# A change to a kernel

A Trainium2 kernel in raw Bass. Each change is traced through the code before it is run; then its result is given, and at the end why.

## The inputs

From the reference program:

~~~python
D_MODEL = 1024
BATCH = 1
SEQ = 512
DEPTH = 2
GRID_W = 64
CTX_LEN = 256
N_MIXERS = 2
N_HEADS = 16
HEAD_DIM = D_MODEL // N_HEADS
NA_KH = 8
NA_KW = 16
SWA_KV_HEADS = 4
SWA_GROUP = N_HEADS // SWA_KV_HEADS
SWA_WINDOW = 128
SWA_BLOCK = 128
D_FF = 4 * D_MODEL
ROPE_BASE = 10000.0
NORM_EPS = 1e-6
NEG_INF = -1e30
N_NA_LAYERS = (DEPTH + 1) // 2
N_SWA_LAYERS = DEPTH // 2
EPS = 1e-6
DA_HEADS = 8
DA_QK_DIM = 64
DA_V_DIM = 2 * DA_QK_DIM
DA_WIDTH = DA_HEADS * DA_V_DIM
Q_BLOCK = 128
ML_HEADS = 4
ML_QK_DIM = 128
ML_V_DIM = 256
ML_WIDTH = ML_HEADS * ML_V_DIM
ML_CHUNK = 128
CONV_WIDTH = 4
SG_GROUPS = 8
SG_CHUNK = 128
SG_WIDTH = 2 * D_MODEL
SG_GROUP_DIM = SG_WIDTH // SG_GROUPS
EVEN_SIZES = (
    DA_HEADS * 2 * DA_QK_DIM,
    DA_HEADS * 2 * DA_QK_DIM,
    DA_WIDTH,
    DA_WIDTH,
    2 * ML_HEADS * ML_QK_DIM,
    ML_WIDTH,
    ML_HEADS,
    ML_HEADS,
    ML_WIDTH,
    ML_WIDTH,
)
EVEN_IN = sum(EVEN_SIZES)
ODD_SIZES = (SG_WIDTH, SG_WIDTH, SG_WIDTH)
def setup_inputs(seed=0):
    out = dict(first_inputs(seed))
    for name, value in second_inputs(seed + 1).items():
        if name != "x":
            out[name + "_2"] = value
    return out
def setup_inputs(seed=0):
    import zlib
    import numpy as np
    out = dict(_drawn_inputs(seed))
    spreads = {}
    factors = {'g_mix': 8.0,
     'g_mlp': 2.837,
     'na_q_gain': 8.0,
     'na_k_gain': 8.0,
     'na_rpb': 8.0,
     'swa_q_gain': 8.0,
     'swa_k_gain': 8.0,
     'swa_sink': 8.0,
     'l0_b_igate_2': 64.0,
     'l0_conv_b_2': 28.59,
     'l0_lambda_q1_2': 18.622,
     'l0_lambda_k1_2': 3.608,
     'l0_lambda_q2_2': 3.496,
     'l0_lambda_k2_2': 200.0,
     'l1_sg_norm_g_2': 29.44,
     'l0_pre_g_2': 3.869,
     'l0_b_fgate_2': 3.567,
     'l0_da_head_g_2': 8.0,
     'l0_ml_head_g_2': 8.0,
     'l0_post_g_2': 6.79,
     'l1_pre_g_2': 4.105,
     'l1_b_spatial_2': 7.535,
     'l1_post_g_2': 7.058}
    for name, (base, spread) in spreads.items():
        noise = np.random.default_rng([zlib.crc32(name.encode()), seed]).standard_normal(out[name].shape)
        drawn = base * np.exp(spread * noise) if base else spread * noise
        out[name] = __import__('jax').numpy.asarray(drawn.astype(out[name].dtype))
    for name, factor in factors.items():
        out[name] = (out[name] * factor).astype(out[name].dtype)
    return out
~~~

## The kernel

This version passes the check below. Parts that the changes do not touch are left out, as marked.

~~~python
from contextlib import ExitStack
import numpy as np
import concourse.bass as bass
from concourse import mybir
ALU = mybir.AluOpType
ACT = mybir.ActivationFunctionType
F32 = mybir.dt.float32
F32R = mybir.dt.float32r
AX_X = mybir.AxisListType.X
P = 128
DM = 1024
KT = DM // P
LAT = 512
CTX = 256
TOK = LAT + CTX
HEADS = 16
DH = 64
PAIRS = HEADS // 2
# ... lines 19 to 53 left out
        self.sem, self.base = sem, CREDIT
    def plan(self, before=(), body=(), rounds=0, after=()):
# ... lines 56 to 60 left out
    def at(self, name, i=None, back=0):
        before, body, after = self.parts
        if name in before:
            return self.base + before.index(name) + 1
        if name in after:
            return self.base + len(before) + len(body) * self.rounds + after.index(name) + 1
        const = self.base + len(before) + body.index(name) + 1 - back * len(body)
        return i * len(body) + const
    def so_far(self, i=None):
        before, body, _ = self.parts
# ... lines 71 to 83 left out
        before, body, _ = self.parts
# ... lines 85 to 110 left out
def allocate(nc, ctx):
# ... lines 112 to 116 left out
    m.sem = sem
# ... lines 118 to 130 left out
    m.bank = ctx.enter_context(nc.psum_tensor("bank", [P, 8, 512], F32))
# ... lines 132 to 135 left out
    m.A, m.D, m.G, m.E = (Steps(sem(x)) for x in
                          ("scalar_steps", "vector_steps", "gpsimd_steps", "tensor_steps"))
# ... lines 138 to 162 left out
def prefetch_loop(sp, m, rounds, widths, last=0):
    k = len(widths)
    loads = [CHUNK] * 2 + widths[2:]
    def one_round(i, count):
        for u in range(count):
# ... lines 168 to 184 left out
        ins = eng.tensor_tensor(m.wl[:, s, w], m.raw[:, s, w], m.wh[:, s, w].bitcast(F32), ALU.subtract)
# ... lines 186 to 342 left out
        ins = eng.tensor_tensor(m.wl[:, s, w], m.raw[:, s, w], m.wh[:, s, w].bitcast(F32), ALU.subtract)
# ... lines 344 to 426 left out
def prologue(nc, m):
    A, D, E = m.A, m.D, m.E
    FIRST = 8
    with ExitStack() as ctx:
# ... lines 431 to 445 left out
        with nc.Block() as block:
# ... lines 447 to 494 left out
            def _(dve):
# ... lines 496 to 516 left out
                for n, (name, f) in enumerate((("q_na", DH ** -0.5), ("q_swa", DH ** -0.5),
# ... lines 518 to 544 left out
class Modulation:
# ... lines 546 to 553 left out
    def half(i, j):
        return (4 + 6 * i + j), 26 + 3 * i + (0, 0, 1, 2, 2, 1)[j], (0, 1, 0, 0, 1, 1)[j]
# ... lines 556 to 563 left out
        m, at = self.m, self.step
# ... lines 565 to 598 left out
def mlp_stage(nc, m, layer, tok, rstd, first, second):
# ... lines 600 to 602 left out
    with ExitStack() as ctx:
# ... lines 604 to 642 left out
        with nc.Block() as block:
            @block.sync
            def _(sp):
                if ada:
# ... lines 647 to 650 left out
                    def modulation(i, j):
                        h, chunk, part = ada.half(i, j)
# ... lines 653 to 811 left out
            def _(dve):
# ... lines 813 to 840 left out
                def modulation(i, j):
                    h, chunk, part = ada.half(i, j)
# ... lines 843 to 908 left out
class Attention:
    def __init__(self, sb, m, units, s_sb, sink=None, kn="kn", v_step="e_v"):
        self.m, self.units, self.s_sb, self.sink, self.kn, self.v_step = m, units, s_sb, sink, kn, v_step
        n = len(units)
        self.n = n
        self.per = n // len({u["head"] for u in units})
# ... lines 915 to 919 left out
        for u in range(n):
# ... lines 921 to 929 left out
            if u % self.per == self.per - 1:
                hd = u // self.per
                a += [f"yh{hd}"]
# ... lines 933 to 936 left out
    def near(self, u):
        return self.units[u]["near"]
    def max_names(self, u):
        return ([f"add{u}", f"ml{u}"] if self.near(u) else []) + [f"mc{u}", f"m{u}"] + (
            [f"mn{u}"] if self.sink is not None else [])
    def exp_names(self, u):
        return ([f"xa{u}"] if self.near(u) else []) + ([f"xs{u}"] if self.sink is not None else []) + [f"x{u}"]
    def norm_names(self, u):
        return ([f"sum{u}"] if self.near(u) else []) + [f"r{u}", f"n{u}"]
# ... lines 946 to 949 left out
    def soft(self, act, i, u):
# ... lines 951 to 954 left out
        if self.near(u):
            w = self.near(u)[1] - self.near(u)[0]
# ... lines 957 to 962 left out
    def act(self, act, i, banks, pt_copies, y_rows, yh, y_tok, between):
        m, A = self.m, self.m.A
        self.soft(act, i, 0)
        for u in range(self.n):
# ... lines 967 to 970 left out
            for dst, src in pt_copies(u, m.lin[banks.buffer(f"pt{u}")]):
# ... lines 972 to 975 left out
            if u % self.per == self.per - 1:
# ... lines 977 to 980 left out
                act.activation(yh(hd), m.lin[banks.buffer(f"y{hd}")][rows_, 0:y_tok], ACT.Copy).then_inc(
                    *A.mark(f"yh{hd}"))
    def maximum(self, dve, i, u, mask, ready):
        m, D = self.m, self.m.D
        bank, st = m.lin[2 + u % 2], self.stat[:, u, :]
# ... lines 986 to 988 left out
        near = self.near(u)
        if near:
            w = near[1] - near[0]
# ... lines 992 to 1005 left out
        elif near:
# ... lines 1007 to 1010 left out
    def normalise(self, dve, i, u):
# ... lines 1012 to 1014 left out
        w = self.near(u)[1] - self.near(u)[0] if self.near(u) else 0
# ... lines 1016 to 1026 left out
    def dve(self, dve, i, banks, mask, ready, y_rows, yh, yl, y_tok):
# ... lines 1028 to 1030 left out
        for u in range(self.n):
# ... lines 1032 to 1034 left out
            if u % self.per == self.per - 1:
                hd = u // self.per
                dve.wait_ge(m.A.sem, m.A.at(f"yh{hd}", i))
                own(dve, D, i)
                dve.tensor_tensor(yl(hd), m.lin[banks.buffer(f"y{hd}")][y_rows(hd), 0:y_tok],
                                  yh(hd).bitcast(F32), ALU.subtract).then_inc(*D.mark(f"e_y{hd}"))
    def scores(self, pe, i, u, query, keys):
# ... lines 1042 to 1045 left out
        bank, near = m.lin[2 + u % 2], self.near(u)
        if near:
            pe.matmul(bank[:, 0:near[1] - near[0]], query(u), keys(u, near[0], near[1]), start=True,
# ... lines 1049 to 1051 left out
    def pe(self, pe, i, banks, query, keys, weigh):
# ... lines 1053 to 1055 left out
        for u in range(self.n):
# ... lines 1057 to 1059 left out
            freed = banks.freed(f"pt{u}", i)
            if freed[0] is m.A.sem:
                pe.wait_ge(*freed)
            w = self.near(u)[1] - self.near(u)[0] if self.near(u) else 0
            cols = range(LAT - w, TOK, P)
            out = m.lin[banks.buffer(f"pt{u}")]
# ... lines 1066 to 1068 left out
            if u % self.per == self.per - 1:
                hd = u // self.per
                pe.wait_ge(m.A.sem, m.A.at(f"e_pt{u}", i))
                weigh(hd, m.lin[banks.buffer(f"y{hd}")]).then_inc(*m.E.mark(f"y{hd}"))
# ... lines 1073 to 1076 left out
        ins = dve.scalar_tensor_tensor(out=m.h[:, n, a:b], in0=m.lin[buffer][:, a:b],
                                       scalar=m.mod[:, layer, gate, n, w:w + 1], in1=m.h[:, n, a:b],
                                       op0=ALU.mult, op1=ALU.add)
# ... lines 1080 to 1082 left out
    def __init__(self, sem, base=0):
        self.sem, self.base = sem, base
    def at(self, n):
        return self.sem, self.base + n
class Linear:
    def __init__(self, m, banks, done, free):
        self.banks, self.done, self.free = [m.bank[:, b, :] for b in banks], done, free
        self.count = len(self.banks)
    def out(self, n):
        return self.banks[n % self.count]
    def ready(self, n):
        return self.done.at(n + 1)
    def before(self, n):
        return self.free[n % self.count].at(n // self.count)
    def read(self, n):
        return self.free[n % self.count].at(n // self.count + 1)
def na_stage(nc, m):
    A, D, E = m.A, m.D, m.E
    QK, NEAR = 3, 4
    with ExitStack() as ctx:
        sb = scratch(nc, ctx, m)
        v = sb("v", [P, 2, 6, 2 * P])
        yh, yl = sb("y_hi", [P, 4, TOK], F32R), sb("y_lo", [P, 4, TOK], F32R)
# ... lines 1106 to 1109 left out
        e = sb("e", [P, 2, LOC + CTX])
        pt = sb("pt", [P, 2, LOC + CTX])
# ... lines 1112 to 1115 left out
        after = Stats(m, (qkn[:, 0, 0, :], qkn[:, 0, 1, :]), qkn[:, 1, 0, :], m.rstd[:, :])
        def count(name):
            return Count(m.sem("na_" + name))
        chunk_in = [Count(m.first_in), count("chunk_in1")]
        chunk_hi, chunk_lo = Count(m.sem("na_chunk_hi"), -1), Count(m.sem("na_chunk_lo"), -1)
        bias_in, bias_last_in = count("bias_in"), count("bias_last_in")
        lin_done, lin_free = count("lin_done"), [count("lin_free0"), count("lin_free1")]
        squared, rstd_done, qk_done = count("squared"), count("rstd"), count("qk_normed")
        scored, turned, weighed, maxed, exped, copied, inverted, normed = (m.shared(n) for n in PER_UNIT)
        max_parts, summed = count("max_parts"), count("summed")
        y_high, set_free = count("y_high"), count("set_free")
# ... lines 1127 to 1140 left out
        for n, at in ((3, (1, 3)), (4, (7,)), (5, (9,)), (6, (12,)), (7, (14,)), (8, (17,)), (9, (19,)), (10, (22,)),
                      (11, (24,)), (12, (27,)), (13, (29,)), (14, (32, 33)), (15, (34, 36))):
# ... lines 1143 to 1162 left out
        use = {x: n for n, x in enumerate(order)}
# ... lines 1164 to 1170 left out
        def banks(G):
            return m.bank[:, 2 + 2 * (G % 3):4 + 2 * (G % 3), :]
        def half(hd):
            return slice(DH * hd, DH * hd + DH)
        WHOLE, UPPER, LOWER = slice(0, P), slice(0, DH), slice(DH, P)
# ... lines 1176 to 1186 left out
        with nc.Block() as block:
# ... lines 1188 to 1258 left out
            def _(act):
# ... lines 1260 to 1273 left out
                def rstd(i, p):
                    n = use["qk", i, summed_sq[p]]
                    act.wait_ge(*lin.ready(n))
                    act.activation(sq[:, p, :], lin.out(n), ACT.Ln, bias=m.misc[:, 0:1],
                                   scale=1.0 / DH).then_inc(lin.free[n % 2].sem)
# ... lines 1279 to 1295 left out
                def exps(G):
                    i, t = groups[G]
                    s, st = banks(G), stat[:, G % 2, :]
# ... lines 1299 to 1301 left out
                    if t < NEAR:
# ... lines 1303 to 1305 left out
                        for hd in range(2):
                            ins = act.activation(e[:, hd, LOC:LOC + CTX], s[:, hd, LOC:LOC + CTX], ACT.Exp,
                                                 bias=st[:, 4 + hd:5 + hd], accum_out=st[:, 10 + hd:11 + hd])
                    else:
                        for hd in range(2):
                            for c in range(2):
                                q = 2 * hd + c
                                ins = act.activation(e[:, hd, c * CTX:c * CTX + CTX],
                                                     s[:, hd, c * CTX:c * CTX + CTX], ACT.Exp,
                                                     bias=st[:, 4 + q:5 + q], accum_out=st[:, 8 + q:9 + q])
                    ins.then_inc(exped.sem)
                def copy(G):
# ... lines 1318 to 1321 left out
                    act.activation(pt[:, :, :], banks(G), ACT.Copy).then_inc(copied.sem)
                def high_y(G):
                    i, t = groups[G]
                    act.wait_ge(*weighed.at(G + 1))
                    if t < NEAR:
                        ins = act.activation(grid(yh[:, i % 4, 0:LAT])[:, :, 16 * t:16 * t + 16],
                                             columns_as_rows(banks(G)[:, 0, 0:P]), ACT.Copy)
                    else:
                        ins = act.activation(yh[:, i % 4, LAT:TOK], banks(G)[:, 0, 0:CTX], ACT.Copy)
                    ins.then_inc(y_high.sem)
# ... lines 1332 to 1377 left out
            def _(dve):
                def normalise_qk(i, p):
# ... lines 1380 to 1384 left out
                    else:
                        for x in range(2):
                            y, c = qk_part(i, p)[:, x, :], slice(x * CTX, x * CTX + CTX)
# ... lines 1388 to 1390 left out
                def maximum(G):
                    i, t = groups[G]
                    s, st = banks(G), stat[:, G % 2, :]
# ... lines 1394 to 1404 left out
                    dve.tensor_reduce(st[:, 2:4], s[:, :, LOC:LOC + CTX], AX_X, ALU.max, negate=True)
# ... lines 1406 to 1413 left out
                def normalise(G):
# ... lines 1415 to 1417 left out
                    if t < NEAR:
# ... lines 1419 to 1422 left out
                        for hd in range(2):
                            x = e[:, hd, local(t).start:LOC + CTX]
                            ins = dve.tensor_scalar(x, x, st[:, 12 + hd:13 + hd], None, ALU.mult)
                    else:
                        dve.reciprocal(st[:, 12:16], st[:, 8:12]).then_inc(inverted.sem)
                        dve.wait_ge(*inverted.at(G + 1))
                        for q in range(4):
                            x = e[:, q // 2, q % 2 * CTX:q % 2 * CTX + CTX]
                            ins = dve.tensor_scalar(x, x, st[:, 12 + q:13 + q], None, ALU.mult)
                    ins.then_inc(normed.sem)
                def low_y(G):
                    i, t = groups[G]
                    dve.wait_ge(*y_high.at(G + 1))
                    if t < NEAR:
                        hi, lo = (grid(y[:, i % 4, 0:LAT])[:, :, 16 * t:16 * t + 16] for y in (yh, yl))
                        o = columns_as_rows(banks(G)[:, 0, 0:P])
                    else:
                        hi, lo = (y[:, i % 4, LAT:TOK] for y in (yh, yl))
                        o = banks(G)[:, 0, 0:CTX]
                    dve.tensor_tensor(lo, o, hi.bitcast(F32), ALU.subtract).then_inc(set_free.sem)
                def gated(j, x):
# ... lines 1444 to 1446 left out
                    for u in range(3):
# ... lines 1448 to 1454 left out
                        else:
                            for k in (2 * x, 2 * x + 1):
                                ins = dve.scalar_tensor_tensor(
                                    out=m.h[:, k, LAT:TOK], in0=lin.out(n)[:, k % 2 * CTX:k % 2 * CTX + CTX],
# ... lines 1459 to 1499 left out
            def _(pe):
# ... lines 1501 to 1517 left out
                def qk(i, p):
# ... lines 1519 to 1525 left out
                    for x in ((p,) if p < 2 else (0, 1)):
                        a, b = (0, LAT) if p < 2 else (LAT, TOK)
                        o = out if p < 2 else out[:, x * CTX:x * CTX + CTX]
# ... lines 1529 to 1553 left out
                def output(j, x):
# ... lines 1555 to 1558 left out
                    pe.wait_ge(*set_free.at(G + 1))
                    w = [t[:, fill[f] % 2, :].rearrange("p (a n) -> p a n", a=2) for t in (m.wh, m.wl)]
                    for u in range(3):
                        n = use["wo", j, 3 * x + u]
                        pe.wait_ge(*lin.before(n))
                        for k in ((2 * x + u,) if u < 2 else (2 * x, 2 * x + 1)):
                            a, b = (0, LAT) if u < 2 else (LAT, TOK)
                            o = lin.out(n) if u < 2 else lin.out(n)[:, k % 2 * CTX:k % 2 * CTX + CTX]
                            for p in range(2):
                                y = (2 * j + p) % 4
                                c = slice(k * P, k * P + P)
                                ins = mm3(pe, o, w[0][:, p, c], w[1][:, p, c], yh[:, y, a:b], yl[:, y, a:b], p == 0,
                                          p == 1)
                        ins.then_inc(lin_done.sem)
                def scores(G):
                    i, t = groups[G]
                    s = banks(G)
                    if t == 0:
                        pe.wait_ge(*qk_done.at(QK * i + QK))
                    if G >= 3:
                        pe.wait_ge(*set_free.at(G - 2))
                    q, k = qkn[:, i % 2, 0, :], qkn[:, i % 2, 1, :]
                    if t < NEAR:
                        c = slice(t * P, t * P + P)
                        a, b = (GRID_H * x for x in NA_KEYS[t])
                        for o, keys in ((local(t), slice(a, b)), (slice(LOC, LOC + CTX), slice(LAT, TOK))):
                            for hd in range(2):
                                r = half(hd)
                                ins = pe.matmul(s[:, hd, o], q[r, c], k[r, keys], start=True, stop=True)
                    else:
                        for c in range(2):
                            for hd in range(2):
                                r = half(hd)
                                ins = pe.matmul(s[:, hd, c * CTX:c * CTX + CTX], q[r, LAT + c * P:LAT + c * P + P],
                                                k[r, LAT:TOK], start=True, stop=True)
                    ins.then_inc(scored.sem)
                def turn(G):
                    i, t = groups[G]
                    s = banks(G)
                    pe.wait_ge(*normed.at(G + 1))
                    for hd in range(2):
# ... lines 1600 to 1604 left out
                        else:
                            for b in range(2):
                                for c in range(2):
                                    o = (2 * b + c) * P
                                    ins = pe.transpose(s[:, hd, o:o + P],
                                                       e[:, hd, c * CTX + b * P:c * CTX + b * P + P], cst(m, "ident"))
                    ins.then_inc(turned.sem)
                def weigh(G):
                    i, t = groups[G]
                    s, vp = banks(G), v[:, i // 2 % 2, :, i % 2 * P:i % 2 * P + P]
# ... lines 1615 to 1618 left out
                    if t < NEAR:
                        blocks = [(tile, keys) for _, tile, keys in LOCAL[t]] + [(4, WHOLE), (5, WHOLE)]
                        for b, (tile, keys) in enumerate(blocks):
                            for hd in range(2):
                                r = half(hd)
                                ins = pe.matmul(s[r, 0, 0:P], vp[keys, tile, r], pt[keys, hd, b * P:b * P + P],
                                                start=(b == 0), stop=(b == 3))
                    else:
                        for b in range(2):
                            for hd in range(2):
                                r = half(hd)
                                ins = pe.matmul(s[r, 0, 0:CTX], vp[:, 4 + b, r], pt[:, hd, b * CTX:b * CTX + CTX],
# ... lines 1631 to 1689 left out
def key_loads(m, at):
    out = []
    for g in range(KV_HEADS):
        part = slice(g % 2 * DH, g % 2 * DH + DH)
# ... lines 1694 to 1696 left out
def swa_stage(nc, m, rstd_u):
    A, D, E = m.A, m.D, m.E
    TILES, PRE = 4, N_ADA + 3 * PAIRS + 32
    with ExitStack() as ctx:
        sb = scratch(nc, ctx, m)
        v = sb("v", [P, 6, KV_HEADS * DH])
        kt = sb("k_rotated", [P, KV_HEADS, TOK])
        qt = sb("q_rotated", [P, 2, 2, LAT])
        yh, yl = sb("y_hi", [P, 4, LAT], F32R), sb("y_lo", [P, 4, LAT], F32R)
# ... lines 1706 to 1708 left out
        e = sb("e", [P, 2, 3 * P + 1 + CTX])
# ... lines 1710 to 1712 left out
                     lambda k, w: m.mod[:, 1, 0, k, w:w + 1], [pt[:, n, :] for n in range(3)] + [e[:, n, 0:LAT] for n in range(2)])
        after = late_stats(m)
        def count(name):
            return Count(m.sem("swa_" + name))
        chunk_in = [count("chunk_in0"), count("chunk_in1")]
        chunk_hi, chunk_lo = count("chunk_hi"), count("chunk_lo")
        tables_in = count("tables_in")
# ... lines 1720 to 1726 stand in the diff
        lin = Linear(m, (0, 1), lin_done, lin_free)
        A.plan()
        D.plan()
        E.plan()
        m.G.plan()
        fills = [("q", 0), ("kk", 0), ("vv", 0), ("q", 1), ("q", 2), ("wo", 0), ("q", 3), ("wo", 1), ("wo", 2), ("wo", 3)]
        beside = {0: ("kk", 1), 1: ("q", 1), 2: ("q", 2), 3: ("wo", 0), 4: ("q", 3), 5: ("wo", 1), 6: ("wo", 2),
# ... lines 1734 to 1754 left out
        use = {x: n for n, x in enumerate(order)}
# ... lines 1756 to 1759 left out
        units = [(i, t) for i in range(PAIRS) for t in range(TILES)]
# ... lines 1761 to 1765 left out
        def width(f, p):
            return CTX if f[0] == "kk" and p else LAT
        def key_half(g, hd, cols):
            return kt[half(hd), g // 2 * 2 + (g % 2 ^ hd), cols]
# ... lines 1770 to 1773 left out
        def sq_of(f, p):
            return flat((v[:, 4:6, :], s_sb[:, :, :])[p]) if f == ("q", 0) else sq[:, p, 0:width(f, p)]
        def banks(G):
            return m.bank[:, 2 + 3 * (G % 2):5 + 3 * (G % 2), :]
        def half(hd):
            return slice(DH * hd, DH * hd + DH)
# ... lines 1780 to 1785 stand in the diff
            @block.sync
            def _(sp):
                def load(f):
                    n, (kind, j), s = fill[f], f, slot[f]
                    if n >= 4:
                        sp.wait_ge(*chunk_lo.at(n - 3))
# ... lines 1792 to 1795 left out
                    else:
                        for g in range(KV_HEADS):
                            sp.dma_start(m.raw[:, s, g * KT * DH:(g + 1) * KT * DH],
                                         m.stream[PRE + 3 * g + 1, :, KT * P:KT * (P + DH)]).then_inc(
# ... lines 1800 to 1820 left out
            def _(act):
# ... lines 1822 to 1835 left out
                def rstd(f, p):
# ... lines 1837 to 1839 left out
                    act.activation(t, lin.out(n)[:, 0:width(f, p)], ACT.Ln, bias=m.misc[:, 0:1], scale=1.0 / DH).then_inc(
# ... lines 1841 to 1843 left out
                def spread_keys(j):
                    act.wait_ge(*roped.at(item["kk", j] + 2))
                    act.activation(kt[half(0), 2 * j + 1, :], kt[half(1), 2 * j, :], ACT.Copy)
                    act.activation(kt[half(1), 2 * j + 1, :], kt[half(0), 2 * j, :], ACT.Copy).then_inc(spread.sem)
# ... lines 1848 to 1853 left out
                def exps(G):
                    i, t = units[G]
                    s, st, w = banks(G), stat[:, G % 2, :], near(t)[2]
# ... lines 1857 to 1862 left out
                    for hd in range(2):
                        ins = act.activation(e[:, hd, 3 * P + 1:3 * P + 1 + CTX], context_scores(s, t, hd), ACT.Exp,
                                             bias=st[:, 4 + hd:5 + hd], accum_out=st[:, 10 + hd:11 + hd])
                    ins.then_inc(exped.sem)
                def copy(G):
                    i, t = units[G]
                    s, w = banks(G), near(t)[2]
# ... lines 1870 to 1872 left out
                    if w == CTX:
                        ins = act.activation(pt[:, 0:2, :], s[:, 0:2, :], ACT.Copy)
                    else:
                        act.activation(pt[:, 0:2, 0:w], s[:, 0:2, 0:w], ACT.Copy)
                        ins = act.activation(pt[:, 2, :], s[:, 2, :], ACT.Copy)
                    ins.then_inc(copied.sem)
# ... lines 1879 to 1885 stand in the diff
                norm.act(act, KT + 2)
                square(("kk", 0), 0)
                rstd(("q", 0), 0)
                high(("vv", 0))
                square(("kk", 0), 1)
                rstd(("q", 0), 1)
# ... lines 1892 to 1898 left out
                for G, (i, t) in enumerate(units):
                    b = beside[i]
                    copy(G)
                    if G + 1 < len(units):
# ... lines 1903 to 1925 left out
            def _(dve):
# ... lines 1927 to 1943 left out
                def maximum(G):
                    i, t = units[G]
                    s, st = banks(G), stat[:, G % 2, :]
                    a, b, w, o = near(t)
                    if G:
                        dve.wait_ge(*exped.at(G))
                    if G == 0:
                        dve.wait_ge(*roped.at(2))
                    if t == 0:
                        ins = dve.tensor_copy(s_sb[:, :, 3 * P], col(m, "sink")[:, 2 * i:2 * i + 2])
# ... lines 1954 to 1959 stand in the diff
                                                       band[:, o:o + w], 1.0, col(m, "sink")[:, h:h + 1], ALU.add,
                                                       ALU.max, st[:, hd:hd + 1])
                    ins.then_inc(max_parts.sem)
                    dve.wait_ge(*max_parts.at(G + 1))
                    dve.scalar_tensor_tensor(out=st[:, 4:6], in0=st[:, 0:2], scalar=-1.0, in1=st[:, 2:4],
                                             op0=ALU.mult, op1=ALU.min).then_inc(maxed.sem)
                def normalise(G):
                    i, t = units[G]
                    st, w = stat[:, G % 2, :], near(t)[2]
# ... lines 1969 to 1972 left out
                    dve.wait_ge(*inverted.at(G + 1))
                    for hd in range(2):
                        y = e[:, hd, 3 * P - w:3 * P + 1 + CTX]
                        ins = dve.tensor_scalar(y, y, st[:, 12 + hd:13 + hd], None, ALU.mult)
                    ins.then_inc(normed.sem)
                def low_y(G):
# ... lines 1979 to 1985 stand in the diff
                    dve.wait_ge(*lin.ready(n))
                    dve.scalar_tensor_tensor(out=m.h[:, k, 0:LAT], in0=lin.out(n), scalar=m.mod[:, 1, 2, k, 0:1],
                                             in1=m.h[:, k, 0:LAT], op0=ALU.mult,
                                             op1=ALU.add).then_inc(lin.free[n % 2].sem)
                norm.dve(dve)
                dve.wait_ge(*tables_in.at(32))
# ... lines 1992 to 1997 left out
                for G, (i, t) in enumerate(units):
                    b = beside[i]
                    if G + 1 < len(units):
# ... lines 2001 to 2009 left out
                    if G + 1 < len(units):
# ... lines 2011 to 2026 left out
            def _(pe):
# ... lines 2028 to 2081 left out
                def values(p):
# ... lines 2083 to 2088 left out
                    for a in range(2):
                        o = lin.out(n)[:, a * CTX:a * CTX + CTX].rearrange("p (g n) -> p g n", g=KV_HEADS)
# ... lines 2091 to 2095 left out
                def output(j, k):
                    f = ("wo", j)
                    n = use["wo", j, k]
                    if k == 0:
                        need(f)
                        G = TILES * (2 * j + 1) + TILES - 1
                        pe.wait_ge(*set_free[G % 2].at(G // 2 + 1))
# ... lines 2103 to 2105 left out
                    for p in range(2):
                        y = (2 * j + p) % 4
                        ins = mm3(pe, lin.out(n), wh[:, p, c], wl[:, p, c], yh[:, y, :], yl[:, y, :], p == 0, p == 1)
                    ins.then_inc(lin_done.sem)
                def scores(G):
                    i, t = units[G]
                    s, g = banks(G), i // 2
                    a, b, w, _ = near(t)
                    if t == 0:
                        pe.wait_ge(*(roped.at(i % 2 + 1) if g == 0 else roped.at(item["q", g] + i % 2 + 1)))
                        if i % 4 == 0:
# ... lines 2117 to 2135 stand in the diff
                    s, w = banks(G), near(t)[2]
                    pe.wait_ge(*normed.at(G + 1))
                    for hd in range(2):
                        for b in range(w // P):
                            pe.transpose(s[:, hd, b * P:b * P + P], e[:, hd, 3 * P - w + b * P:4 * P - w + b * P],
                                         cst(m, "ident"))
                        for b in range(2):
                            ins = pe.transpose(context_scores(s, t, hd)[:, b * P:b * P + P],
                                               e[:, hd, 3 * P + 1 + b * P:4 * P + 1 + b * P], cst(m, "ident"))
                    ins.then_inc(turned.sem)
                def weigh(G):
                    i, t = units[G]
# ... lines 2148 to 2155 stand in the diff
                    n = w // P
                    for k in range(n + 2):
                        tile = a // P + k if k < n else 4 + k - n
# ... lines 2159 to 2165 stand in the diff
                queries_first()
                keys(0, 0)
                sums(("q", 0), 0)
                swaps(("q", 0), 0)
                keys(0, 1)
                sums(("q", 0), 1)
# ... lines 2172 to 2180 left out
                for G, (i, t) in enumerate(units):
# ... lines 2182 to 2200 left out
                    if G + 2 < len(units):
# ... lines 2202 to 2206 left out
        for name in PER_UNIT:
            m.spent(name, len(units))
# ... lines 2209 to 2215 left out
def diff_stage(nc, m, rstd_u):
    A, D, E = m.A, m.D, m.E
    H, TILES, PRE = 8, 4, N_ADA + 3 * PAIRS + 32 + 3 * KV_HEADS + 32
    m.y = m.ctx.enter_context(nc.sbuf_tensor("y_sum", [P, KT, LAT], F32))
    with ExitStack() as ctx:
# ... lines 2221 to 2228 left out
        yh, yl = sb("y_hi", [P, 4, LAT], F32R), sb("y_lo", [P, 4, LAT], F32R)
        norm = Apply(m, rstd_u, LAT, lambda k, w: col(m, "pre0")[:, k:k + 1], None,
                     [t[:, n, :] for t in (z, gate) for n in range(2)])
        def count(name):
            return Count(m.sem("diff_" + name))
        chunk_in = [count("chunk_in0"), count("chunk_in1")]
        chunk_hi, chunk_lo = count("chunk_hi"), count("chunk_lo")
        causal_in = count("causal_in")
        lin_done, lin_free = count("lin_done"), [count("lin_free0"), count("lin_free1")]
        scored, turned, weighed, maxed, exped, copied, inverted, normed = (m.shared(n) for n in PER_UNIT)
        max_parts, scaled = count("max_parts"), count("scaled")
        o_squared, rstd_done, gate_exp = count("o_squared"), count("rstd"), count("gate_exp")
        gate_add, gate_inv, gated = count("gate_add"), count("gate_inv"), count("gated")
        o_gated, o_normed, y_high, y_done = count("o_gated"), count("o_normed"), count("y_high"), count("y_done")
# ... lines 2243 to 2272 left out
        use = {x: n for n, x in enumerate(order)}
# ... lines 2274 to 2279 left out
        units = [(i, t) for i in range(H) for t in range(TILES)]
        def used(n):
            return lin_done.at(last_use[fills[n][0]](fills[n][1]) + 1)
        def banks(G):
            return m.bank[:, 2 + 2 * (G % 2):4 + 2 * (G % 2), :]
        def o_bank(i):
            return m.bank[:, 6 + i % 2, :]
        def half(c):
            return slice(DH * c, DH * c + DH)
        with nc.Block() as block:
# ... lines 2290 to 2323 left out
            def _(act):
# ... lines 2325 to 2330 left out
                def query(i):
                    n = use["q", i]
                    act.wait_ge(*lin.ready(n))
                    act.activation(qk[:, i % 2, 0, :], lin.out(n), ACT.Copy, scale=DH ** -0.5).then_inc(
# ... lines 2335 to 2351 left out
                def exps(G):
                    i, t = units[G]
# ... lines 2354 to 2361 left out
                def copy(G):
                    i, t = units[G]
# ... lines 2364 to 2366 left out
                    act.activation(pt[:, 0:(t + 1) * P], banks(G)[:, 0, 0:(t + 1) * P], ACT.Copy).then_inc(copied.sem)
# ... lines 2368 to 2380 left out
                def high_y(i):
                    act.wait_ge(*o_normed.at(i + 1))
                    act.activation(yh[:, i % 4, :], o[:, :], ACT.Copy).then_inc(y_high.sem)
# ... lines 2384 to 2397 left out
                for G, (i, t) in enumerate(units):
# ... lines 2399 to 2402 left out
                    if G + 1 < len(units):
# ... lines 2404 to 2452 left out
            def _(dve):
                def maximum(G):
                    i, t = units[G]
                    s, st, w = banks(G), stat[:, G % 2, :], (t + 1) * P
# ... lines 2457 to 2465 left out
                def combine(G):
                    i, t = units[G]
# ... lines 2468 to 2493 left out
                def low_y(i):
                    dve.wait_ge(*y_high.at(i + 1))
                    dve.tensor_tensor(yl[:, i % 4, :], o[:, :], yh[:, i % 4, :].bitcast(F32),
# ... lines 2497 to 2509 left out
                for G, (i, t) in enumerate(units):
# ... lines 2511 to 2516 left out
                    if G + 1 < len(units):
# ... lines 2518 to 2549 left out
            def _(pe):
# ... lines 2551 to 2606 left out
                def output(j, k):
# ... lines 2608 to 2613 left out
                    for h in range(2):
                        y = (2 * j + h) % 4
                        ins = mm3(pe, lin.out(n), wh[:, h, k, :], wl[:, h, k, :], yh[:, y, :], yl[:, y, :], h == 0,
                                  h == 1)
                    ins.then_inc(lin_done.sem)
                def scores(G):
                    i, t = units[G]
                    s, w = banks(G), (t + 1) * P
# ... lines 2622 to 2624 left out
                    for c in range(2):
                        r = half(c)
# ... lines 2627 to 2629 left out
                def turn(G):
                    i, t = units[G]
                    pe.wait_ge(*normed.at(G + 1))
                    for b in range(t + 1):
                        ins = pe.transpose(banks(G)[:, 0, b * P:b * P + P], e[:, 0, b * P:b * P + P], cst(m, "ident"))
                    ins.then_inc(turned.sem)
                def weigh(G):
                    i, t = units[G]
# ... lines 2638 to 2653 left out
                for G, (i, t) in enumerate(units):
# ... lines 2655 to 2691 left out
                    if G + 2 < len(units):
# ... lines 2693 to 2700 left out
        for name in PER_UNIT:
            m.spent(name, len(units))
# ... lines 2703 to 2707 left out
def mlstm_stage(nc, m, loaded):
    A, D, E = m.A, m.D, m.E
    H, NC, PRE = 4, LAT // P, N_ADA + 3 * PAIRS + 32 + 3 * KV_HEADS + 32 + 24
    with ExitStack() as ctx:
# ... lines 2712 to 2734 left out
        yh, yl = ([t[:, 4 * n:4 * n + 4, LAT:TOK] for n in range(2)] for t in (m.uh, m.ul))
        wg_h, wg_l = yh[0], yl[0]
        hm4 = hm[:, :, :].rearrange("p j (a n) -> p (j a) n", a=2)
        def count(name):
            return Count(m.sem("ml_" + name))
# ... lines 2740 to 2743 left out
        squared, rstd_done, z_exp, y_done, y_high = (m.shared(n) for n in ("squared", "rooted", "z_act", "y_done", "y_high"))
        conv, qk_exp, qk_add, qk_inv, qk_done = (count(n) for n in ("conv", "qk_exp", "qk_add", "qk_inv", "qk_done"))
        o_add, o_inv, z_add, z_inv = (count(n) for n in ("o_add", "o_inv", "z_add", "z_inv"))
        dm_done, den_max, den_inv, o_den = (count(n) for n in ("dm_done", "den_max", "den_inv", "o_den"))
        qk_log, o_log, z_log = count("qk_log"), count("o_log"), count("z_log")
        y_gated, y_normed = count("y_gated"), count("y_normed")
# ... lines 2750 to 2778 left out
        use = {y: n for n, y in enumerate(order)}
# ... lines 2780 to 2786 left out
        with nc.Block() as block:
# ... lines 2788 to 2810 left out
            def _(act):
# ... lines 2812 to 2884 left out
                def high_y(i):
# ... lines 2886 to 2888 left out
                    act.activation(yh[i % 2], hm4, ACT.Copy).then_inc(y_high.sem)
# ... lines 2890 to 2961 left out
            def _(dve):
# ... lines 2963 to 3071 left out
                def low_y(i):
                    dve.wait_ge(*y_high.at(i + 1))
                    dve.tensor_tensor(yl[i % 2], hm4, yh[i % 2].bitcast(F32), ALU.subtract).then_inc(y_done.sem)
# ... lines 3075 to 3193 left out
            def _(pe):
# ... lines 3195 to 3293 left out
                def project_out(i, tiles=range(KT)):
# ... lines 3295 to 3297 left out
                    for k in tiles:
                        n, c = use["wo", i, k], slice(k * P, k * P + P)
                        pe.wait_ge(*lin.before(n))
                        for a in range(2):
                            r = slice(2 * a, 2 * a + 2)
                            ins = mm3(pe, lin.out(n), wh[:, a, c], wl[:, a, c], yh[i % 2][:, r, :], yl[i % 2][:, r, :], a == 0,
# ... lines 3304 to 3352 left out
        for name, n in (("small", 48), ("squared", H), ("rooted", H), ("z_act", 2 * H), ("y_done", H), ("y_high", H)):
# ... lines 3354 to 3356 left out
def odd_stage(nc, m, post0, first_fills, out):
    NC, G, GD, PRE = LAT // P, 8, 256, N_ADA + 3 * PAIRS + 32 + 3 * KV_HEADS + 32 + 24 + 20
    with ExitStack() as ctx:
# ... lines 3360 to 3369 left out
        yh, yl = ([t[:, 4 * n:4 * n + 4, LAT:TOK] for n in range(2)] for t in (m.uh, m.ul))
        y4 = y[:, :, :].rearrange("p j (a n) -> p (j a) n", a=2)
        post1 = late_stats(m)
        def count(name):
            return Count(m.sem("odd_" + name))
# ... lines 3375 to 3377 left out
        squared, rooted, z_act, y_done, y_high = (m.shared(n) for n in ("squared", "rooted", "z_act", "y_done", "y_high"))
        post_y, post_h, high_u, low_u, staged_done, gated, y_low = (
            count(n) for n in ("post_y", "post_h", "high_u", "low_u", "staged", "gated", "y_low"))
# ... lines 3381 to 3395 left out
        use = {x: n for n, x in enumerate(order)}
# ... lines 3397 to 3405 left out
        with nc.Block() as block:
# ... lines 3407 to 3440 left out
            def _(act):
# ... lines 3442 to 3489 left out
                for i in range(G):
# ... lines 3491 to 3501 left out
                    act.activation(yh[i % 2], y4, ACT.Copy).then_inc(y_high.sem)
# ... lines 3503 to 3511 left out
            def _(dve):
# ... lines 3513 to 3596 left out
                def low(i):
                    dve.wait_ge(*y_high.at(i + 1))
                    dve.tensor_tensor(yl[i % 2], y4, yh[i % 2].bitcast(F32), ALU.subtract).then_inc(y_low.sem)
# ... lines 3600 to 3630 left out
            def _(pe):
# ... lines 3632 to 3702 left out
                def project_out(i):
# ... lines 3704 to 3706 left out
                    for k in range(KT):
                        n, c = use["wo", i, k], slice(k * P, k * P + P)
                        pe.wait_ge(*lin.before(n))
                        for a in range(2):
                            r = slice(2 * a, 2 * a + 2)
                            ins = mm3(pe, lin.out(n), wh[:, a, c], wl[:, a, c], yh[i % 2][:, r, :], yl[i % 2][:, r, :], a == 0,
# ... lines 3713 to 3755 left out
def weight_stream(x):
# ... lines 3757 to 3774 left out
    for g in range(KV_HEADS):
        a, b, kv = 4 * DH * g, 4 * DH * (g + 1), DM + DH * g
        out.append(columns(w, [(a, b)]))
        out.append(np.concatenate([columns(w, [(kv, kv + DH), (kv, kv + DH)]),
                                   columns(w, [(kv + KV_HEADS * DH, kv + KV_HEADS * DH + DH)])], axis=1))
# ... lines 3780 to 3829 left out
def constants():
    p = np.arange(P)
    ident = np.eye(P)
    halves = (p[:, None] // DH == p[None, :] // DH)
# ... lines 3834 to 3839 left out
    where = np.where((p % DH // 32)[:, None] == 0, (t // GRID_W)[None, :], (t % GRID_W)[None, :])
# ... lines 3841 to 3857 left out
    both = np.concatenate([full[:, :, 1:15], full[:, :, 0:14]], axis=1)
# ... lines 3859 to 3866 left out
    for at, cols in ((0, w[:, 0:4]), (32, w[:, 4:8])):
# ... lines 3868 to 3880 left out
    ins = [nc.dram_tensor(n, a.shape, mybir.dt.from_np(a.dtype), kind="ExternalInput").ap()
           for n, a in arrays.items()]
# ... lines 3883 to 3887 left out
~~~

## The check

Each version is built for the chip and then run in the instruction-level simulator with its race detector on. The run must end, and the outputs must be finite and agree with the reference within bounds. A version can fail by a data race, a semaphore race, a deadlock, NaN or inf, wrong values, a read of memory that it has not written, or a refusal by the build. The simulator fills memory that was never written with NaN and refuses most reads of bytes that still belong to an earlier tile.

## Change 1, to the kernel above

~~~diff
--- before.py
+++ after.py
@@ -1720,7 +1720,7 @@
         lin_done, lin_free = count("lin_done"), [count("lin_free0"), count("lin_free1")]
         squared, rstd_done = count("squared"), count("rstd")
         by_sin, by_cos, added, roped = count("by_sin"), count("by_cos"), count("added"), count("roped")
-        first_ctx, spread = count("first_ctx"), count("spread")
+        first_ctx, last_near, spread = count("first_ctx"), count("last_near"), count("spread")
         scored, turned, weighed, maxed, exped, copied, inverted, normed = (m.shared(n) for n in PER_UNIT)
         max_parts, summed = count("max_parts"), count("summed")
         y_high, set_free = count("y_high"), [count("set_free0"), count("set_free1")]
@@ -1780,6 +1780,8 @@
         def near(t):
             a, b = max(0, t - 1) * P, min(4, t + 2) * P
             return a, b, b - a, a - (t - 1) * P
+        def result(G):
+            return banks(G)[:, 1 if near(units[G][1])[2] == CTX else 2, 0:P]
         def context_scores(s, t, hd):
             return s[:, hd, CTX:LAT] if near(t)[2] == CTX else s[:, 2, hd * CTX:hd * CTX + CTX]
         with nc.Block() as block:
@@ -1879,7 +1881,7 @@
                 def high_y(G):
                     i, t = units[G]
                     act.wait_ge(*weighed.at(G + 1))
-                    act.activation(yh[:, i % 4, t * P:t * P + P], banks(G)[:, 2, 0:P], ACT.Copy).then_inc(y_high.sem)
+                    act.activation(yh[:, i % 4, t * P:t * P + P], result(G), ACT.Copy).then_inc(y_high.sem)
                 norm.act(act, 0, KT + 2)
                 square(("q", 0), 0)
                 square(("q", 0), 1)
@@ -1954,6 +1956,8 @@
                     dve.wait_ge(*scored.at(G + 1))
                     c = s[:, 0:2, CTX:LAT] if w == CTX else s[:, 2, :].rearrange("p (h n) -> p h n", h=2)
                     dve.tensor_reduce(st[:, 2:4], c, AX_X, ALU.max, negate=True)
+                    if w != CTX:
+                        dve.wait_ge(*last_near.at(2 * i + (t == 2) + 1))
                     for hd in range(2):
                         h = 2 * i + hd
                         ins = dve.tensor_tensor_reduce(s_sb[:, hd, 3 * P - w:3 * P], s[:, hd, 0:w],
@@ -1979,7 +1983,7 @@
                     i, t = units[G]
                     q = slice(t * P, t * P + P)
                     dve.wait_ge(*y_high.at(G + 1))
-                    dve.tensor_tensor(yl[:, i % 4, q], banks(G)[:, 2, 0:P], yh[:, i % 4, q].bitcast(F32),
+                    dve.tensor_tensor(yl[:, i % 4, q], result(G), yh[:, i % 4, q].bitcast(F32),
                                       ALU.subtract).then_inc(set_free[G % 2].sem)
                 def gated(j, k):
                     n = use["wo", j, k]
@@ -2117,19 +2121,24 @@
                             pe.wait_ge(*spread.at(i // 4 + 1))
                     q, c = qt[:, g % 2, i % 2, :], slice(t * P, t * P + P)
                     A_, B_ = half(0), half(1)
-                    pe.matmul(s[:, 0, 0:w], q[A_, c], key_half(g, 0, slice(a, b)), start=True, stop=True)
-                    pe.matmul(s[:, 1, 0:w], q[B_, c], key_half(g, 1, slice(a, b)), start=True, stop=True)
                     if w == CTX:
+                        pe.matmul(s[:, 0, 0:w], q[A_, c], key_half(g, 0, slice(a, b)), start=True, stop=True)
+                        pe.matmul(s[:, 1, 0:w], q[B_, c], key_half(g, 1, slice(a, b)), start=True, stop=True)
                         pe.matmul(context_scores(s, t, 0), q[A_, c], key_half(g, 0, slice(LAT, TOK)), start=True, stop=True)
                         pe.matmul(context_scores(s, t, 1), q[B_, c], key_half(g, 1, slice(LAT, TOK)), start=True,
                                   stop=True).then_inc(scored.sem)
                     else:
+                        pe.matmul(s[:, 0, 0:w], q[A_, c], key_half(g, 0, slice(a, b)), start=True, stop=True)
+                        if G >= 4:
+                            pe.wait_ge(*set_free[G % 2].at(G // 2 - 1))
+                        pe.matmul(context_scores(s, t, 1), q[B_, c], key_half(g, 1, slice(LAT, TOK)), start=True,
+                                  stop=True).then_inc(first_ctx.sem)
                         if G >= 2:
                             pe.wait_ge(*set_free[G % 2].at(G // 2))
+                        pe.matmul(s[:, 1, 0:w], q[B_, c], key_half(g, 1, slice(a, b)), start=True,
+                                  stop=True).then_inc(last_near.sem)
+                        pe.wait_ge(*first_ctx.at(2 * i + (t == 2) + 1))
                         pe.matmul(context_scores(s, t, 0), q[A_, c], key_half(g, 0, slice(LAT, TOK)), start=True,
-                                  stop=True).then_inc(first_ctx.sem)
-                        pe.wait_ge(*first_ctx.at(2 * i + (t == 2) + 1))
-                        pe.matmul(context_scores(s, t, 1), q[B_, c], key_half(g, 1, slice(LAT, TOK)), start=True,
                                   stop=True).then_inc(scored.sem)
                 def turn(G):
                     i, t = units[G]
@@ -2148,8 +2157,6 @@
                     s, g = banks(G), i // 2
                     a, b, w, _ = near(t)
                     pe.wait_ge(*copied.at(G + 1))
-                    if w == CTX and G >= 2:
-                        pe.wait_ge(*set_free[G % 2].at(G // 2))
                     if G == 0:
                         pe.wait_ge(*lin.read(use["vv", 0, 1]))
                         pe.wait_ge(*lin.read(use["vv", 0, 2]))
@@ -2159,7 +2166,7 @@
                         for hd in range(2):
                             p = pt[:, hd, k * P:k * P + P] if k < n or w == CTX else pt[
                                 :, 2, hd * CTX + (k - n) * P:hd * CTX + (k - n + 1) * P]
-                            ins = pe.matmul(s[half(hd), 2, 0:P], v[:, tile, g * DH:g * DH + DH], p, start=(k == 0),
+                            ins = pe.matmul(result(G)[half(hd), :], v[:, tile, g * DH:g * DH + DH], p, start=(k == 0),
                                             stop=(k == n + 1))
                     ins.then_inc(weighed.sem)
                 keep_busy(pe, m, lin.out(0), 2)
~~~

### Trace

1. Hunks in order.
- Counts: adds `last_near`, a new semaphore named `swa_last_near`.
- New helper `result(G)`: bank index 1 of the set when the near width is CTX (256), otherwise index 2, columns 0:128.
- `high_y`: the ScalarE read moves to `result(G)`.
- `maximum`: VectorE gains a wait on `last_near` when `w != CTX`.
- `low_y`: the VectorE read moves to `result(G)`.
- `scores`: the wide branch is reordered to near 0, context 1, near 1, context 0, with waits on `set_free` and `first_ctx`. The narrow branch keeps its order.
- `weigh`: drops the narrow `set_free` wait.
- `weigh`: the matmul output moves to `result(G)`.

2. Geometry. `near(0)` gives 0..256, w=256. `near(1)` gives 0..384, w=384. `near(2)` gives 128..512, w=384. `near(3)` gives 256..512, w=256. With G = 4i+t, `banks(G)` is banks 2,3,4 for even G and 5,6,7 for odd G. The even set sees t = 0,2,0,2 and the odd set t = 1,3,1,3, so narrow and wide units alternate in each set. Results lie in:
- G=0: bank 3
- G=1: bank 7
- G=2: bank 4
- G=3: bank 6
- G=4: bank 3
- G=5: bank 7

The last units are G=30 (t=2, bank 4) and G=31 (t=3, bank 6).

3. Do writer and readers agree on the place? `weigh` writes `result(G)[half(hd), :]`; `high_y` and `low_y` read `result(G)` with the same G. The shape is [128,128], and each half is [64,128], matching the previous output. `units` and `near` are defined before the helper is called. All operands stay PSUM operands of TensorE, ScalarE and VectorE, all legal. They agree.

4. Narrow `scores`, G=4 (banks 2 and 3). The predecessor in the set is G=2, whose result is in bank 4. Near 0 and context 0 go to bank 2, near 1 and context 1 to bank 3. Could `low_y(2)` still be reading? It reads bank 4 only. Banks 2 and 3 were last read by `copy(2)`, and `weigh(2)` waited on `copied.at(3)` before `scores(4)`, issued as G+2 in the loop. Each bank receives only one row half, so no two row tiles meet in one bank.

5. Narrow `weigh` without its wait, G=4. It writes bank 3 columns 0:128. Was the removed wait `set_free[0].at(2)` still needed? It guarded bank 4, holding G=2's result, and this unit no longer writes bank 4. Bank 3 holds the transposes for `pt`, read by `activation(pt[:, 0:2, :], s[:, 0:2, :], ...)`, which signals `copied`; `copied.at(5)` is waited. G=3 gives the same with bank 6, and G=31 likewise. The guard's purpose moves to the next writer of index 2.

6. Wide `scores`, first trips. G=1: near 0 to bank 5, context 1 to bank 7 columns 256:512, no `set_free` wait, near 1 to bank 6, context 0 to bank 7. No unit used that set before. G=2: near 0 to bank 2. Context 1 goes to bank 4 without a wait, since `G >= 4` is false. Does G=0 leave anything in bank 4? Its context scores sit in banks 2 and 3, its transposes also, its copy reads indices 0:2, and its result is in bank 3. So bank 4 is untouched by G=0. Near 1 then writes bank 3 behind `set_free[0].at(1)`, which is `low_y(0)`, itself behind `high_y(0)`. The result is safe.

7. Wide `scores`, middle and last. G=5: context 1 to bank 7, last used by G=1's result, with the wait `set_free[1].at(1)`. Odd units increment it at G=1, 3, 5, so value 1 is G=1. Near 1 waits `at(2)`, which is G=3 with its result in bank 6. G=6: `set_free[0].at(2)` covers G=0 and G=2, and bank 4 belonged to G=2; `at(3)` covers G=4 in bank 3. G=30: `at(14)` covers even units to G=26 and `at(15)` covers G=28. Each count is exact.

8. Near 0 in bank index 0 before any wait: can it hit a reader of G-2? For G=5 the predecessor G=3 keeps its result in bank 6; bank 5 was last read by `copy(3)`, which `weigh(3)` awaited. The Trainium skill's PSUM page names collisions by bank and quadrant; bank 5 differs from bank 6, so a concurrent `high_y(3)` does not collide.

9. Two row tiles in one bank. Context 1 (row half B) and context 0 (half A) share bank index 2. The skill's PSUM page says writes from different row tiles into one bank must be kept apart. `pe.wait_ge(*first_ctx.at(2 * i + (t == 2) + 1))` stands before context 0, and `first_ctx` is now incremented by context 1: G=1 gives 1, G=2 gives 2, G=5 gives 3, G=30 gives 16. Near 1 uses half B in index 1, while near 0 uses half A in index 0. Earlier full-row writes of `weigh` in index 1 ended before `set_free`. This closes.

10. Is everything complete when `maximum` reads? `scored` rides on context 0, the last matmul. Context 1 is ordered by `first_ctx`. Near 0 is an earlier half A matmul; near 1 gets its own wait `last_near.at(2 * i + (t == 2) + 1)` before `tensor_tensor_reduce`. Increments occur once per wide unit: 1, 2, 3, 4, up to 16 for i=7. `tensor_reduce`, ahead of that wait, reads only index 2. The skill's TensorE page also states that matmuls end in program order.

11. Accumulation bits. For a narrow unit, `start=(k == 0)` clears bank index 1 over partitions 0-63 for hd 0 and 64-127 for hd 1: different quadrants, so interleaved groups do not clear each other. No other open group lives there, and the `pt` data is already copied out. Scores all use `start=True`.

12. Could it lock? `scores(G)` for a wide unit waited `set_free[G%2].at(G//2)` before the change too, within the same function; the added `at(G//2 - 1)` is weaker. `last_near` fires before `scored` on the same queue, after a wait that `scored` already needed. `first_ctx` waits on an earlier matmul that does not depend on it. Removing the `weigh` wait only loosens things. No new cycle appears.

13. Waits that others may have leaned on. `output` names its own `set_free[G % 2].at(G // 2 + 1)`, and `high_y` its own `weighed`. For the reuse of `yh` and `yl` by i % 4, the loop order that these waits rely on is among lines left out, as is the total semaphore count; one more is added. Each semaphore touched has one incrementing engine in this stage, so no wait can be met by a foreign increment.

14. Weighing. The riskiest new access is context 1 of a wide unit writing index 2 early; `set_free[G % 2].at(G // 2 - 1)` closes it for G>=4, and G=0's absence from index 2 closes it for G=2. Near 1 over the narrow result is closed by `at(G // 2)`. No fault is found; the remaining doubt is the unseen semaphore total and the omitted lines. The forecast is a pass.

Verdict before the run: it passes the check (chance of passing: 88 in 100).

### Result

The version passed the check. It also gave the right result on a Trainium2 chip.

## Why change 1 passed

A near version failed with a data race:

~~~text
PsumBankConflict: PSUM bank conflict (core 0): Activation READ(bank) and the earlier PE WRITE(bank) both use PSUM bank 4, partitions 0-31, and nothing orders them: the earlier instruction is PE instruction #6250 and engine Activation is only synchronized with PE instructions through #6248.
Prior Instruction I-10280 :  PE Matmult out=[dt.float32@bank_set+2304:[[4096, 128], [1, 256]]] in=[dt.float32@k_rotated_4_set+197888:[[3072, 64], [1, 256]], dt.float32@q_rotated_4_set+131328:[[2048, 64], [1, 128]]] start_tensor_calc=True stop_tensor_calc=True tile_size=(64, 128) tile_position=(64, 0)  update:S[swa_first_ctx]++1
[cut]
~~~

From that version to this one (the hunks that bear on the fault; one other is left out):

~~~diff
--- before.py
+++ after.py
@@ -1781,4 +1781,6 @@
             a, b = max(0, t - 1) * P, min(4, t + 2) * P
             return a, b, b - a, a - (t - 1) * P
+        def result(G):
+            return banks(G)[:, 1 if near(units[G][1])[2] == CTX else 2, 0:P]
         def context_scores(s, t, hd):
             return s[:, hd, CTX:LAT] if near(t)[2] == CTX else s[:, 2, hd * CTX:hd * CTX + CTX]
@@ -1880,5 +1882,5 @@
                     i, t = units[G]
                     act.wait_ge(*weighed.at(G + 1))
-                    act.activation(yh[:, i % 4, t * P:t * P + P], banks(G)[:, 2, 0:P], ACT.Copy).then_inc(y_high.sem)
+                    act.activation(yh[:, i % 4, t * P:t * P + P], result(G), ACT.Copy).then_inc(y_high.sem)
                 norm.act(act, 0, KT + 2)
                 square(("q", 0), 0)
@@ -1982,5 +1984,5 @@
                     q = slice(t * P, t * P + P)
                     dve.wait_ge(*y_high.at(G + 1))
-                    dve.tensor_tensor(yl[:, i % 4, q], banks(G)[:, 2, 0:P], yh[:, i % 4, q].bitcast(F32),
+                    dve.tensor_tensor(yl[:, i % 4, q], result(G), yh[:, i % 4, q].bitcast(F32),
                                       ALU.subtract).then_inc(set_free[G % 2].sem)
                 def gated(j, k):
@@ -2128,11 +2130,13 @@
                     else:
                         pe.matmul(s[:, 0, 0:w], q[A_, c], key_half(g, 0, slice(a, b)), start=True, stop=True)
+                        if G >= 4:
+                            pe.wait_ge(*set_free[G % 2].at(G // 2 - 1))
                         pe.matmul(context_scores(s, t, 1), q[B_, c], key_half(g, 1, slice(LAT, TOK)), start=True,
                                   stop=True).then_inc(first_ctx.sem)
+                        if G >= 2:
+                            pe.wait_ge(*set_free[G % 2].at(G // 2))
                         pe.matmul(s[:, 1, 0:w], q[B_, c], key_half(g, 1, slice(a, b)), start=True,
                                   stop=True).then_inc(last_near.sem)
                         pe.wait_ge(*first_ctx.at(2 * i + (t == 2) + 1))
-                        if G >= 2:
-                            pe.wait_ge(*set_free[G % 2].at(G // 2))
                         pe.matmul(context_scores(s, t, 0), q[A_, c], key_half(g, 0, slice(LAT, TOK)), start=True,
                                   stop=True).then_inc(scored.sem)
@@ -2165,5 +2167,5 @@
                             p = pt[:, hd, k * P:k * P + P] if k < n or w == CTX else pt[
                                 :, 2, hd * CTX + (k - n) * P:hd * CTX + (k - n + 1) * P]
-                            ins = pe.matmul(s[half(hd), 2, 0:P], v[:, tile, g * DH:g * DH + DH], p, start=(k == 0),
+                            ins = pe.matmul(result(G)[half(hd), :], v[:, tile, g * DH:g * DH + DH], p, start=(k == 0),
                                             stop=(k == n + 1))
                     ins.then_inc(weighed.sem)
~~~

In a wide unit, context 1 writes bank index 2 before `set_free[G % 2].at(G // 2)` is waited. It could therefore meet the ScalarE or VectorE read of the result of G-2. That unit is always narrow, and `result(G)` places its result in index 1, so index 2 is not in use by it. Index 2 last held the wide unit G-4. `pe.wait_ge(*set_free[G % 2].at(G // 2 - 1))` covers that one: value 2 at G=6 counts the VectorE reads of G=0 and G=2. Near 1 does overwrite the narrow result in index 1, and it now stands behind `at(G // 2)`.

In the near version `high_y` and `low_y` read `banks(G)[:, 2, 0:P]` for every unit, and context 1 had no `set_free` wait. The message names that write: offset 2304 is bank 4, column 256, with row tile `(64, 0)` and `S[swa_first_ctx]++1`. The Activation read is likely `high_y(G - 2)`, because a narrow `copy` reads only indices 0:2. Disjoint columns do not help. The rule, from the Trainium skill's PSUM page and from the message, is that two engines on one bank and 32-partition quadrant need an order.

The trace in hindsight. The forecast was right. Steps 6 and 7 decided it: the counts 1 and 2 at G=5, 2 and 3 at G=6, and 14 and 15 at G=30 all recount correctly.

Step 14 credits the `at(G // 2 - 1)` wait alone for G>=4. The narrow placement of G-2 in index 1, shown in step 2, is the other half, and it is what the near version lacked.

Step 4 rested on loop lines left out for `weigh(2)` before `scores(4)`, and step 13 left `yh`/`yl` reuse and the semaphore total open. The pass in the simulator and the right result on the chip settle these for this version.

To carry over. When a matmul is moved ahead of a buffer-free wait, list per PSUM bank which earlier unit's result last lay there and which engine reads it, then check that the remaining wait counts that unit. Disjoint columns in the same bank and quadrant do not replace that order.
